# Last level of the blocked triangular inverse regrouped by tile pair and head parity, with part of its copies moved to GpSimd

A Trainium2 kernel in raw Bass, reviewed for correctness before it was run.

## The reference

~~~python
import jax, jax.numpy as jnp
from jax import lax
import numpy as np
D_MODEL = 1024
BATCH = 1
SEQ = 2048
DEPTH = 1
CHUNK = 64
EPS = 1e-6
GDN_HEADS = 4
GDN_DK = 128
GDN_DV = 128
GDN_QK_W = GDN_HEADS * GDN_DK
GDN_V_W = GDN_HEADS * GDN_DV
CONV_WIDTH = 4
CONV_CH = 2 * GDN_QK_W + GDN_V_W
ATTN_Q_HEADS = 8
ATTN_KV_HEADS = 2
ATTN_GROUP = ATTN_Q_HEADS // ATTN_KV_HEADS
ATTN_HEAD_DIM = 64
ATTN_Q_W = ATTN_Q_HEADS * ATTN_HEAD_DIM
ATTN_KV_W = ATTN_KV_HEADS * ATTN_HEAD_DIM
WINDOW = 128
WINDOW_CHUNKS = WINDOW // CHUNK
MIX_W = GDN_V_W + ATTN_Q_W
D_FF = 4 * D_MODEL
IN_SIZES = [GDN_QK_W, GDN_QK_W, GDN_V_W, GDN_V_W, GDN_HEADS, GDN_HEADS, ATTN_Q_W, ATTN_KV_W, ATTN_KV_W]
IN_COLS = sum(IN_SIZES)
IN_SPLITS = [sum(IN_SIZES[:i + 1]) for i in range(len(IN_SIZES) - 1)]
kernel_name = 'hybrid_gdn_swa_streaming_block'
def _rmsnorm(x, w):
    xf = x.astype(jnp.float32)
    y = xf * lax.rsqrt(jnp.mean(xf * xf, axis=-1, keepdims=True) + EPS)
    return (y * w.astype(jnp.float32)).astype(x.dtype)
def _l2norm(x):
    return x * lax.rsqrt(jnp.sum(x * x, axis=-1, keepdims=True) + EPS)
def _causal_conv(x, w):
    return lax.conv_general_dilated(
        x, w[:, None, :].astype(x.dtype), window_strides=(1,),
        padding=[(CONV_WIDTH - 1, 0)], dimension_numbers=('NWC', 'WIO', 'NWC'),
        feature_group_count=x.shape[-1])
def _gated_delta_rule(q, k, v, g, beta):
    f32 = jnp.float32
    B, S, H, DK = q.shape
    DV = v.shape[-1]
    n = S // CHUNK
    q = _l2norm(q.astype(f32)) * (DK ** -0.5)
    k = _l2norm(k.astype(f32))
    v = v.astype(f32)
    def chunks(t):
        return t.reshape(B, n, CHUNK, H, -1).transpose(0, 3, 1, 2, 4)
    q, k, v = chunks(q), chunks(k), chunks(v)
    g = g.astype(f32).reshape(B, n, CHUNK, H).transpose(0, 3, 1, 2)
    beta = beta.astype(f32).reshape(B, n, CHUNK, H).transpose(0, 3, 1, 2)
    gc = jnp.cumsum(g, axis=-1)
    idx = jnp.arange(CHUNK)
    incl = idx[:, None] >= idx[None, :]
    strict = idx[:, None] > idx[None, :]
    decay = jnp.exp(jnp.where(incl, gc[..., :, None] - gc[..., None, :], -jnp.inf))
    kb = k * beta[..., None]
    a = jnp.where(strict, jnp.einsum('bhncd,bhnsd->bhncs', kb, k) * decay, 0.0)
    lower = a + jnp.eye(CHUNK, dtype=f32)
    u = lax.linalg.triangular_solve(lower, v * beta[..., None], left_side=True,
                                    lower=True, unit_diagonal=True)
    w = lax.linalg.triangular_solve(lower, kb * jnp.exp(gc)[..., None], left_side=True,
                                    lower=True, unit_diagonal=True)
    qk = jnp.einsum('bhncd,bhnsd->bhncs', q, k) * decay
    q_dec = q * jnp.exp(gc)[..., None]
    k_dec = k * jnp.exp(gc[..., -1:] - gc)[..., None]
    g_last = jnp.exp(gc[..., -1])
    xs = tuple(jnp.moveaxis(t, 2, 0) for t in (qk, q_dec, k_dec, u, w, g_last))
    def step(state, inp):
        qk_i, q_dec_i, k_dec_i, u_i, w_i, gl_i = inp
        v_new = u_i - jnp.einsum('bhcd,bhde->bhce', w_i, state)
        o = (jnp.einsum('bhcd,bhde->bhce', q_dec_i, state)
             + jnp.einsum('bhcs,bhse->bhce', qk_i, v_new))
        state = state * gl_i[..., None, None] + jnp.einsum('bhcd,bhce->bhde', k_dec_i, v_new)
        return state, o
    state0 = jnp.zeros((B, H, DK, DV), f32)
    _, o = lax.scan(step, state0, xs)
    return o.transpose(1, 0, 3, 2, 4).reshape(B, S, H, DV)
def _banded(t):
    P = WINDOW_CHUNKS - 1
    n = t.shape[1]
    tp = jnp.pad(t, [(0, 0), (P, 0)] + [(0, 0)] * (t.ndim - 2))
    return jnp.concatenate([tp[:, o:o + n] for o in range(WINDOW_CHUNKS)], axis=2)
def _sliding_window_attention(q, k, v, sinks, q_norm_w, k_norm_w):
    f32 = jnp.float32
    B, S, _, d = q.shape
    n = S // CHUNK
    P = WINDOW_CHUNKS - 1
    WC = WINDOW_CHUNKS * CHUNK
    q = _rmsnorm(q, q_norm_w)
    k = _rmsnorm(k, k_norm_w)
    qc = q.reshape(B, n, CHUNK, ATTN_KV_HEADS, ATTN_GROUP, d)
    kb = _banded(k.reshape(B, n, CHUNK, ATTN_KV_HEADS, d))
    vb = _banded(v.reshape(B, n, CHUNK, ATTN_KV_HEADS, d))
    s = jnp.einsum('bnqhgd,bnkhd->bnhgqk', qc, kb).astype(f32) * (d ** -0.5)
    qi = jnp.arange(CHUNK)[:, None]
    kj = jnp.arange(WC)[None, :]
    dist = jnp.abs(qi + P * CHUNK - kj).astype(f32)
    slopes = jnp.exp2(-8.0 * jnp.arange(1, ATTN_Q_HEADS + 1, dtype=f32) / ATTN_Q_HEADS)
    slopes = slopes.reshape(ATTN_KV_HEADS, ATTN_GROUP)
    s = s - slopes[:, :, None, None] * dist
    chunk_idx = jnp.arange(n)[:, None]
    valid = (chunk_idx - P + kj // CHUNK) >= 0
    s = jnp.where(valid[None, :, None, None, None, :], s, -jnp.inf)
    sink = sinks.astype(f32).reshape(ATTN_KV_HEADS, ATTN_GROUP)[None, None, :, :, None, None]
    m = jnp.maximum(jnp.max(s, axis=-1, keepdims=True), sink)
    p = jnp.exp(s - m)
    p = p / (jnp.sum(p, axis=-1, keepdims=True) + jnp.exp(sink - m))
    o = jnp.einsum('bnhgqk,bnkhd->bnqhgd', p.astype(v.dtype), vb)
    return o.reshape(B, S, ATTN_Q_W)
def setup_inputs(seed: int = 0) -> dict:
    key = jax.random.key(seed)
    ks = jax.random.split(key, 16)
    f32 = jnp.float32
    x = jax.random.normal(ks[0], (BATCH, SEQ, D_MODEL), f32)
    norm1_w = 1.0 + 0.02 * jax.random.normal(ks[1], (DEPTH, D_MODEL), f32)
    w_in = jax.random.normal(ks[2], (DEPTH, D_MODEL, IN_COLS), f32) * D_MODEL ** -0.5
    conv_w = jax.random.normal(ks[3], (DEPTH, CONV_WIDTH, CONV_CH), f32) * CONV_WIDTH ** -0.5
    a_log = jnp.log(jax.random.uniform(ks[4], (DEPTH, GDN_HEADS), f32, minval=1.0, maxval=16.0))
    dt = jnp.exp(jax.random.uniform(ks[5], (DEPTH, GDN_HEADS), f32,
                                    minval=float(np.log(1e-3)), maxval=float(np.log(1e-1))))
    dt_bias = dt + jnp.log(-jnp.expm1(-dt))
    gdn_norm_w = 1.0 + 0.02 * jax.random.normal(ks[6], (DEPTH, GDN_DV), f32)
    q_norm_w = 1.0 + 0.02 * jax.random.normal(ks[7], (DEPTH, ATTN_HEAD_DIM), f32)
    k_norm_w = 1.0 + 0.02 * jax.random.normal(ks[8], (DEPTH, ATTN_HEAD_DIM), f32)
    sinks = 0.5 * jax.random.normal(ks[9], (DEPTH, ATTN_Q_HEADS), f32)
    w_out = jax.random.normal(ks[10], (DEPTH, MIX_W, D_MODEL), f32) * MIX_W ** -0.5
    norm2_w = 1.0 + 0.02 * jax.random.normal(ks[11], (DEPTH, D_MODEL), f32)
    w1 = jax.random.normal(ks[12], (DEPTH, D_MODEL, D_FF), f32) * D_MODEL ** -0.5
    w2 = jax.random.normal(ks[13], (DEPTH, D_FF, D_MODEL), f32) * D_FF ** -0.5
    return {'x': x, 'norm1_w': norm1_w, 'w_in': w_in, 'conv_w': conv_w, 'a_log': a_log,
            'dt_bias': dt_bias, 'gdn_norm_w': gdn_norm_w, 'q_norm_w': q_norm_w,
            'k_norm_w': k_norm_w, 'sinks': sinks, 'w_out': w_out, 'norm2_w': norm2_w,
            'w1': w1, 'w2': w2}
def reference(x, norm1_w, w_in, conv_w, a_log, dt_bias, gdn_norm_w, q_norm_w, k_norm_w,
              sinks, w_out, norm2_w, w1, w2):
    f32 = jnp.float32
    B, S, _ = x.shape
    for l in range(DEPTH):
        h = _rmsnorm(x, norm1_w[l])
        proj = h @ w_in[l]
        gq, gk, gv, gz, gb, ga, aq, ak, av = jnp.split(proj, IN_SPLITS, axis=-1)
        qkv = jax.nn.silu(_causal_conv(jnp.concatenate([gq, gk, gv], axis=-1), conv_w[l]))
        cq, ck, cv = jnp.split(qkv, [GDN_QK_W, 2 * GDN_QK_W], axis=-1)
        beta = jax.nn.sigmoid(gb.astype(f32))
        g = -jnp.exp(a_log[l].astype(f32)) * jax.nn.softplus(ga.astype(f32) + dt_bias[l].astype(f32))
        o_gdn = _gated_delta_rule(cq.reshape(B, S, GDN_HEADS, GDN_DK),
                                  ck.reshape(B, S, GDN_HEADS, GDN_DK),
                                  cv.reshape(B, S, GDN_HEADS, GDN_DV), g, beta)
        z = gz.astype(f32).reshape(B, S, GDN_HEADS, GDN_DV)
        o_gdn = (o_gdn * lax.rsqrt(jnp.mean(o_gdn * o_gdn, axis=-1, keepdims=True) + EPS)
                 * gdn_norm_w[l].astype(f32) * jax.nn.silu(z))
        o_gdn = o_gdn.astype(x.dtype).reshape(B, S, GDN_V_W)
        o_attn = _sliding_window_attention(
            aq.reshape(B, S, ATTN_Q_HEADS, ATTN_HEAD_DIM),
            ak.reshape(B, S, ATTN_KV_HEADS, ATTN_HEAD_DIM),
            av.reshape(B, S, ATTN_KV_HEADS, ATTN_HEAD_DIM),
            sinks[l], q_norm_w[l], k_norm_w[l])
        mix = jnp.concatenate([o_gdn, o_attn.astype(x.dtype)], axis=-1)
        x = x + mix @ w_out[l]
        h2 = _rmsnorm(x, norm2_w[l])
        x = x + jnp.square(jax.nn.relu(h2 @ w1[l])) @ w2[l]
    return x
_drawn_inputs = setup_inputs
def setup_inputs(seed=0):
    import zlib
    import numpy as np
    out = dict(_drawn_inputs(seed))
    spreads = {}
    factors = {'norm1_w': 3.592,
     'gdn_norm_w': 6.614,
     'q_norm_w': 8.0,
     'k_norm_w': 8.0,
     'sinks': 6.464,
     'norm2_w': 10.592}
    for name, (base, spread) in spreads.items():
        noise = np.random.default_rng([zlib.crc32(name.encode()), seed]).standard_normal(out[name].shape)
        drawn = base * np.exp(spread * noise) if base else spread * noise
        out[name] = __import__('jax').numpy.asarray(drawn.astype(out[name].dtype))
    for name, factor in factors.items():
        out[name] = (out[name] * factor).astype(out[name].dtype)
    return out
~~~

## The kernel before

This version passed the check below.

Parts that the change does not touch are left out, as marked.

~~~python
import math
from contextlib import ExitStack
import numpy as np
import concourse.bass as bass
from concourse import mybir
F32 = mybir.dt.float32
F32R = mybir.dt.float32r
ALU = mybir.AluOpType
ACT = mybir.ActivationFunctionType
AX = mybir.AxisListType
P = 128
D = 1024
SEQ = 2048
TOK = 512
GROUPS = SEQ // TOK
TILES = TOK // P
KT = D // P
HEADS = 4
PAIRS = 4
STEPS = 8
HD = 64
BLOCK = 16
QUADS = 4
EARLY = 3
LEVELS = 3
EPS = 1e-6
Q_SCALE = P * EPS ** 0.5
NEG = -1e30
CONV, GATE = 12, 4
U_BA, U_CONV, U_AV, U_AK, U_AQ, U_Z = 0, 1, 13, 14, 15, 19
U_PAD, U_OUT, U_MLP = 23, 24, 32
UNITS = 96
NORMS = 5
SLOTS = 4
XPARTS = 4
C_N1, C_N2, C_CONV, C_GN, C_QN, C_KN, C_ALOG, C_DT, C_BLK, C_SINK = 0, 8, 16, 64, 65, 66, 67, 68, 69, 71
C_SGN = C_SINK + 2 * PAIRS
N_PAR = C_SGN + 1
K_ID, K_ONE, K_MEAN, K_MEANX, K_HALF, K_CAUS, K_LEV = 0, 1, 2, 3, 4, 5, 6
N_CONST = K_LEV + 1
# ... lines 41 to 45 left out
def build(nc, x, w, par, con, bias, out):
    with ExitStack() as ctx:
        def sb(name, shape, dt=F32, scope=ctx):
            return scope.enter_context(nc.sbuf_tensor(name, shape, dt))
        def signal(name, per_group, credit=0, step=1):
            return Signal(ctx.enter_context(nc.semaphore(name)), per_group, credit, step)
# ... lines 52 to 122 left out
        row_copy = nc.dram_tensor("row_copy", (HEADS, TOK), F32, kind="Internal").ap()
        ps = ctx.enter_context(nc.psum_tensor("ps", [P, 8, 512], F32))
        SC, PT, OV, NS, A0 = 0, 2, 3, 1, 6
        GRAM, KQ = 4, 0
        VROW, KROW = 2, 3
        ROWT = NS
        def lev(t):
            return 4 + t
        def outb(t, k):
# ... lines 132 to 134 left out
        I = cst[:, K_ID, :]
        R = slice(0, 2 * HEADS)
        X, E, U, L = (rw[R, i] for i in range(4))
        def wide(v):
            return v.unsqueeze(2).to_broadcast([P, HEADS, P])
        LB, GC, NB, BIAS, DGC, EGC, CB, CD, SS, LSS, VB, EGL = (slice(4 * i, 4 * i + 4) for i in range(12))
        MAX, NMAX, SUM, SEXP, RDEN, SNK = (slice(4 * i, 4 * i + 4) for i in range(6))
        def flat(m):
            return m.rearrange("p h c -> p (h c)")
        def chunk(e):
            return slice(HD * e, HD * e + HD)
        def first_half(m, l):
# ... lines 147 to 153 left out
        def mix(t):
            return ti[:, 2 + t % 2]
        def by_block(m):
            return m.rearrange("p (i b x) -> p i b x", b=2, x=BLOCK)
        def quadrant(n):
            return slice(32 * n, 32 * n + 32)
        def quad(m, rows, n):
            return m[rows][:, :, :, quadrant(n % 2)].rearrange("j s h (b i) -> j i b (s h)", b=2)
        def slot(t):
            return 2 * (t % 2) + t // 2
        def across(e, t):
            return chunk((e + t) % 2)
        PAIRED = ((0, 1), (2, 3))
        t_blk, x_blk = (ti[:, 2 * n:2 * n + 2].rearrange("p t h c -> p (t h c)").rearrange(
            "p (s h c) -> p s h c", s=TILES, h=HEADS) for n in range(2))
        late_first = list(range(EARLY, KT)) + list(range(EARLY))
        def early(m, k):
            return m[:, 16 - EARLY + k]
        diag_in = flat(xi[:, 0])
        diag_ti, diag_xi = (pts[:, n].rearrange("p e k -> p (e k)") for n in range(2))
        diag_turned = ss[:, 0].rearrange("p e k -> p (e k)")
        def blocks(m, b):
            return m[:, 0:17 * BLOCK].rearrange("p (m x) -> p m x", x=34 * b)[:, :, 0:2 * b * BLOCK].rearrange(
                "p m (r c) -> p m r c", c=BLOCK)
        def row_tile(t):
# ... lines 179 to 181 left out
        par_loaded = ctx.enter_context(nc.semaphore("par_loaded"))
        mean_loaded = ctx.enter_context(nc.semaphore("mean_loaded"))
        const_loaded = ctx.enter_context(nc.semaphore("const_loaded"))
        bias_loaded = ctx.enter_context(nc.semaphore("bias_loaded"))
        init_done = ctx.enter_context(nc.semaphore("init_done"))
        init_act = ctx.enter_context(nc.semaphore("init_act"))
# ... lines 188 to 195 left out
        y_stored = signal("y_stored", KT, step=16)
        xs_free = signal("xs_free", 1, credit=1)
        tb_zeroed = ctx.enter_context(nc.semaphore("tb_zeroed"))
        blk_in = signal("blk_in", 1)
        blk_ext = signal("blk_ext", 4)
        packed = signal("packed", QUADS * TILES)
        blk_out = signal("blk_out", 2)
        ti_put = signal("ti_put", QUADS // 2)
        ti_added = signal("ti_added", QUADS // 2)
        xi_put = signal("xi_put", 2 * QUADS)
        blk = signal("blk", 19)
        zeroed = signal("zeroed", 2)
        N1, N2 = ({n: signal(f"{n}{i}", c) for n, c in
                   (("sq_ready", KT), ("acc_ready", KT), ("mean_done", 1), ("rt_ln", 1), ("rt_ready", 1),
                    ("hh_ready", KT), ("h_ready", KT))} for i in (1, 2))
        ht_ready = signal("ht_ready", KT)
        early_hi = signal("early_hi", EARLY)
        early_lo = signal("early_lo", EARLY)
        raw_ready = signal("raw_ready", 3 * CONV, credit=6)
        tap_done = signal("tap_done", 4 * CONV)
        silu_done = signal("silu_done", CONV, credit=2)
        z_ready = signal("z_ready", GATE)
        copied = signal("copied", 6)
        half_ready = ctx.enter_context(nc.semaphore("half_ready"))
        nsq_full = signal("nsq_full", NORMS)
# ... lines 221 to 232 left out
        B = {n: signal(n, TILES) for n in
# ... lines 234 to 244 left out
        A = {n: signal(n, STEPS) for n in
# ... lines 246 to 256 left out
        def _(sp):
            def load(u, s, dst_wait=None):
                sp.dma_start(stage[:, s], w[u].rearrange("p (k m) -> p k m", k=KT)).then_inc(w_loaded[s].sem, 16)
            sp.dma_start(prm[:], par).then_inc(par_loaded, 16)
            sp.dma_start(cst[:, K_MEANX], con[:, K_MEANX]).then_inc(mean_loaded, 16)
            sp.wait_ge(next_loaded[1].sem, next_loaded[1].after(0, 1))
            def next_slots(g, i, r):
# ... lines 264 to 272 left out
        def _(pool):
# ... lines 274 to 281 left out
            for part in (slice(0, K_MEANX), slice(K_MEANX + 1, N_CONST)):
                pool.dma_start(cst[:, part], con[:, part]).then_inc(const_loaded, 16)
            pool.wait_ge(unit_done.sem, unit_done.after(0, 1))
            pool.dma_start(bia[:], bias.rearrange("p (v j e k) -> p v j e k", v=2, j=2, e=2)).then_inc(bias_loaded, 16)
            with pool.Fori(0, GROUPS) as g:
                def wt(s, t):
                    pool.wait_ge(s.sem, s.after(g, t + 1))
                def probabilities(n):
                    pool.wait_ge(A["rden"].sem, A["rden"].after(g, n + 1))
                    nc.gpsimd.tensor_tensor(pp[:, n % 2], pp[:, n % 2],
                                            att[:, n % 2, RDEN].unsqueeze(2).to_broadcast([P, 4, P]),
                                            ALU.mult).then_inc(A["p_ready"].sem, 1)
                pool.wait_ge(row_dve.sem, row_dve.after(g, row_dve.per_group))
                pool.nop(nofuse=True)
                pool.dma_start(row_copy, row[HEADS:2 * HEADS, :]).then_inc(row_saved.sem, 16)
                pool.wait_ge(row_saved.sem, row_saved.after(g, 1))
                pool.nop(nofuse=True)
                pool.dma_start(rowb[:], row_copy.unsqueeze(0).to_broadcast([P, HEADS, TOK])).then_inc(row_spread.sem, 16)
                for t in range(TILES):
                    q_tile = qkvz[:, 0:4, t * P:t * P + P]
                    wt(B["egl"], t)
                    wt(B["q2_r"], t)
                    wt(B["p_kq"], t)
                    nc.gpsimd.tensor_tensor(q_tile, q_tile, eg[:, t % 2], ALU.mult).then_inc(B["qd_r"].sem, 1)
                    k_tile = qkvz[:, 4:8, t * P:t * P + P]
                    wt(B["p_kt"], t)
                    nc.gpsimd.tensor_tensor(k_tile, k_tile, eg[:, t % 2], ALU.mult).then_inc(B["ks_r"].sem, 1)
                pool.wait_ge(normed.sem, normed.after(g, NORMS + 1))
                pool.nop(nofuse=True)
                nc.gpsimd.memset(ti[:], 0.0).then_inc(zeroed.sem, 1)
                pool.wait_ge(blk_in.sem, blk_in.after(g, 1))
                pool.nop(nofuse=True)
                nc.gpsimd.memset(xi[:], 0.0).then_inc(zeroed.sem, 1)
                pool.wait_ge(zeroed.sem, zeroed.after(g, 2))
                pool.wait_ge(blk_out.sem, blk_out.after(g, 2))
                pool.nop(nofuse=True)
                for n in range(QUADS):
                    r = quadrant(n)
                    nc.gpsimd.tensor_copy(
                        quad(x_blk[:, 0:2], r, n).rearrange("j i b x -> j x b i"),
                        by_block(diag_xi[r])[:, :, :, 0:2 * HEADS].rearrange("j i b x -> j x b i")).then_inc(xi_put.sem, 1)
                pool.wait_ge(xi_put.sem, xi_put.after(g, QUADS))
                pool.nop(nofuse=True)
                for n in range(QUADS):
                    r = quadrant((n + 2) % QUADS)
                    nc.gpsimd.tensor_copy(
                        quad(x_blk[:, 2:4], r, n).rearrange("j i b x -> j x b i"),
                        by_block(diag_xi[quadrant(n)])[:, :, :, 2 * HEADS:].rearrange("j i b x -> j x b i")).then_inc(xi_put.sem, 1)
                pool.wait_ge(xi_put.sem, xi_put.after(g, 2 * QUADS))
                for n in range(STEPS):
                    probabilities(n)
                pool.wait_ge(B["p_oo"].sem, B["p_oo"].after(g, TILES))
                pool.nop(nofuse=True)
                for part in (slice(0, 2), slice(6, KT)):
                    pool.dma_start(xs[:, part], x[g, :, part]).then_inc(x_edge.sem, 16)
                pool.wait_ge(B["o2"].sem, B["o2"].after(g, TILES))
                pool.nop(nofuse=True)
                pool.dma_start(xs[:, 2:6], x[g, :, 2:6]).then_inc(x_mid.sem, 16)
                pool.wait_ge(unit_done.sem, unit_done.after(g, U_MLP + 32 + 16))
                pool.nop(nofuse=True)
                load_next((g + 1) % GROUPS)
                for m in range(KT):
                    pool.wait_ge(res.sem, res.after(g, 2 * KT + m + 1))
# ... lines 345 to 354 left out
        def _(act):
            def split_hi(g, u, n=0, k=KT):
# ... lines 357 to 359 left out
                act.wait_ge(unit_done.sem, unit_done.after(g, u + (n - 1)))
                act.copy(w_h[:, b, 0:k], stage[:, s, 0:k]).then_inc(w_hi.sem, 1)
            def square(N, g, k, src):
                if k >= 2:
# ... lines 364 to 374 left out
            def n1_high(g, k):
                act.wait_ge(ht_ready.sem, ht_ready.after(g, k + 1))
                act.copy(h_h[:, k], ht[:, k % 2]).then_inc(N1["hh_ready"].sem, 1)
            act.wait_ge(par_loaded, 16)
            act.wait_ge(init_done, 1)
# ... lines 380 to 389 left out
            act.wait_ge(const_loaded, 32)
            act.copy(k_half[:], cst[:, K_HALF, :]).then_inc(half_ready, 1)
            with act.Fori(0, GROUPS) as g:
                split_hi(g, 0, 1)
# ... lines 394 to 407 left out
                def conv_input(i, s, split=True):
                    if split:
                        split_hi(g, i * 4, s + 2)
                    act.wait_ge(unit_done.sem, unit_done.after(g, i * 4 + s + 2))
                    act.copy(raw[:, s % 2, 3:], ps[:, A0 + (s + 1) % 2, :]).then_inc(raw_ready.sem, 1)
                    act.copy(raw[:, s % 2, 0:3], tail[:, i * 4 + s, :]).then_inc(raw_ready.sem, 1)
                    act.wait_ge(raw_ready.sem, raw_ready.after(g, (i * 4 + s) * 3 + 2))
                    act.nop(nofuse=True)
                    act.copy(tail[:, i * 4 + s, :], ps[:, A0 + (s + 1) % 2, TOK - 3:]).then_inc(raw_ready.sem, 1)
                for s in range(4):
                    conv_input(0, s, s > 0)
# ... lines 419 to 437 left out
                def norm_hi(n):
# ... lines 439 to 441 left out
                    act.nop(nofuse=True)
                    act.activation(nq_h[:, n % 2], aq[:, n - 1] if n else akr[:], ACT.Square).then_inc(nsq_hi.sem, 1)
                def norm_root(n):
                    act.wait_ge(nsum_done.sem, nsum_done.after(g, n + 1))
# ... lines 446 to 450 left out
                def decay(t):
# ... lines 452 to 456 left out
                    wt(B["eg_r"], t)
                    act.copy(sm[:, t, EGL].unsqueeze(2), eg[:, a, :, P - 1:P]).then_inc(B["egl"].sem, 1)
                def key_log(t):
                    wt(B["ssk"], t)
# ... lines 461 to 478 left out
                def pack(t):
                    wt(B["at_r"], t)
                    act.nop(nofuse=True)
                    for n in range(QUADS):
                        r = quadrant(n)
                        act.copy(by_block(diag_in[r])[:, :, :, HEADS * slot(t):HEADS * slot(t) + HEADS].rearrange("j i b h -> j h b i"),
                                 at_[r, t][:, :, r].rearrange("j h (b i) -> j h b i", b=2)).then_inc(packed.sem, 1)
                def tile(t):
                    decay(t)
# ... lines 488 to 491 left out
                act.wait_ge(unit_done.sem, unit_done.after(g, U_AV + 1))
                act.copy(avr[:, 0:HD], avr[:, TOK:]).then_inc(vt_ready.sem, 1)
                act.wait_ge(vt_ready.sem, vt_ready.after(g, 1))
                act.copy(avr[:, HD:], ps[:, A0 + 1, :]).then_inc(copied.sem, 1)
                tile(0)
                split_hi(g, CONV, U_AQ - CONV)
                pack(0)
                act.wait_ge(unit_done.sem, unit_done.after(g, U_AK + 1))
                act.copy(akr[:], ps[:, A0, :]).then_inc(copied.sem, 1)
                norm_hi(0)
                tile(1)
                split_hi(g, CONV, U_AQ + 1 - CONV)
                pack(1)
                for j in range(PAIRS):
                    act.wait_ge(unit_done.sem, unit_done.after(g, U_AQ + j + 1))
                    act.copy(aq[:, j], ps[:, A0 + (U_AQ + j) % 2, :]).then_inc(copied.sem, 1)
                    norm_hi(j + 1)
                    if j < 2:
# ... lines 510 to 514 left out
                    if j == 3:
                        act.wait_ge(vt_sum.sem, vt_sum.after(g, 1))
                        act.copy(vt[:].rearrange("p c t k -> p c (t k)"), ps[:, PT:PT + 2, :]).then_inc(vt_ready.sem, 1)
                split_hi(g, CONV, U_Z + 2 - CONV)
                norm_root(PAIRS)
                act.preload_act_table_set("silu_and_others")
                for m in range(GATE):
# ... lines 522 to 525 left out
                    if m == 2:
                        act.wait_ge(blk_out.sem, blk_out.after(g, 1))
                        act.wait_ge(zeroed.sem, zeroed.after(g, 1))
                        act.nop(nofuse=True)
                        for n in range(QUADS // 2):
# ... lines 531 to 537 left out
                    act.wait_ge(A["nmax"].sem, A["nmax"].after(g, n + 1))
                    for i in range(4):
                        act.activation(pp[:, b, i], ss[:, b, i], ACT.Exp, bias=att[:, b, NMAX][:, i:i + 1],
                                       accum_out=att[:, b, SUM][:, i:i + 1])
                    act.wait_ge(A["snk"].sem, A["snk"].after(g, n + 1))
                    act.activation(att[:, b, SEXP], att[:, b, SNK], ACT.Exp).then_inc(A["es_r"].sem, 1)
                def pt_copy(n):
                    act.wait_ge(A["p_pt"].sem, A["p_pt"].after(g, n + 1))
                    act.copy(pts[:, n % 2], heads(PT)).then_inc(A["ptc"].sem, 1)
                def att_out(t):
                    act.wait_ge(p_ov.sem, p_ov.after(g, t + 1))
                    act.copy(h_h[:, 4:8, t * P:t * P + P], heads(OV)).then_inc(ahi.sem, 1)
                def flip(l, t):
                    act.wait_ge(p_x.sem, p_x.after(g, l * TILES + t + 1))
                    if l == 0:
                        act.copy(x_blk[:, slot(t)], ps[:, lev(t), 0:HEADS * HD].rearrange("p (h c) -> p h c", h=HEADS)
                                 ).then_inc(x_ready.sem, 1)
                    else:
                        if t == 0:
                            act.wait_ge(zeroed.sem, zeroed.after(g, 2))
                        act.copy(xi[64:P, t, :, 64:P], ps[64:P, lev(t), 0:HEADS * HD].rearrange("p (h c) -> p h c", h=HEADS)
                                 ).then_inc(x_ready.sem, 1)
                def corner(t):
                    act.wait_ge(p_u.sem, p_u.after(g, 2 * TILES + t + 1))
                    act.copy(xi[0:64, t].rearrange("p h (e c) -> p e h c", e=2),
                             ps[0:64, lev(t), :].rearrange("p (e h c) -> p e h c", e=2, h=HEADS)).then_inc(x_ready.sem, 1)
                def v_copy(t):
                    wt(B["p_vv"], t)
                    act.copy(v_new(t), heads(outb(t, 1))).then_inc(B["vnc"].sem, 1)
                def out_square(t):
                    wt(B["p_oo"], t)
                    act.activation(at_[:, t], heads(outb(t, 0)), ACT.Square).then_inc(B["osq_r"].sem, 1)
                def out_root(t):
                    wt(B["p_on"], t)
                    act.activation(o_root(t), heads(outb(t, 1)), ACT.Ln, bias=eps[:, 1:2]).then_inc(B["oln"].sem, 1)
                    wt(B["oln"], t)
                    act.activation(o_root(t), o_root(t), ACT.Exp, scale=-0.5).then_inc(B["orr"].sem, 1)
                def mix_hi(t):
                    wt(B["o2"], t)
                    act.copy(h_h[:, 0:4, t * P:t * P + P], mix(t)).then_inc(B["mhi"].sem, 1)
                exps(0)
                for t in range(TILES):
                    flip(0, t)
                exps(1)
                pt_copy(0)
                exps(2)
                for t in range(TILES):
                    flip(1, t)
                pt_copy(1)
                exps(3)
                att_out(0)
                for t in range(2):
                    corner(t)
                pt_copy(2)
                for t in range(2, 4):
                    corner(t)
                exps(4)
                pt_copy(3)
                v_copy(0)
                att_out(1)
                exps(5)
                pt_copy(4)
                out_square(0)
                split_hi(g, CONV, U_OUT - CONV)
                exps(6)
                v_copy(1)
                out_root(0)
                pt_copy(5)
# ... lines 606 to 634 left out
                for n, k in enumerate(late_first):
# ... lines 636 to 641 left out
                    if n == KT - EARLY - 1:
                        split_hi(g, U_MLP, 1)
                def up(half, i, s, first=False):
                    n = i * 4 + (half * 16 + s)
                    if first:
# ... lines 647 to 673 left out
        def _(dve):
# ... lines 675 to 681 left out
            def rows_low(g, n):
                own(w_lo, g, n + 1)
                cols = slice(HD, HD + 2 * HEADS)
                dve.tensor_copy(w_h[:, 0, :, cols], w_l[:, 0, :, cols].bitcast(F32)).then_inc(ba_lo.sem, 1)
            def acc_add(N, g, k):
                dve.wait_ge(N["sq_ready"].sem, N["sq_ready"].after(g, k + 1))
# ... lines 688 to 730 left out
            with dve.Fori(0, GROUPS) as g:
# ... lines 732 to 878 left out
                def scatter():
# ... lines 880 to 889 left out
                    split_lo(g, CONV, U_Z + 3 - CONV)
                    dve.wait_ge(zeroed.sem, zeroed.after(g, 1))
                    own(blk_out, g, 1)
                    for n in range(QUADS // 2, QUADS):
# ... lines 894 to 959 left out
                    dve.tensor_tensor(att[:, b, RDEN], att[:, b, SUM], att[:, b, SEXP], ALU.add).then_inc(A["den_r"].sem, 1)
                    own(A["den_r"], g, n + 1)
                    dve.reciprocal(att[:, b, RDEN], att[:, b, RDEN]).then_inc(A["rden"].sem, 1)
                def att_out(t):
                    tile = slice(t * P, t * P + P)
                    dve.wait_ge(ahi.sem, ahi.after(g, t + 1))
                    dve.tensor_tensor(h_l[:, 4:8, tile], heads(OV), h_h[:, 4:8, tile].bitcast(F32),
                                      ALU.subtract).then_inc(alo.sem, 1)
                def mask(l, t):
                    dve.wait_ge(p_y.sem, p_y.after(g, l * TILES + t + 1))
                    if l == 0 and t == 0:
                        wt(B["ks_r"], TILES - 1)
                    if l < LEVELS - 1:
                        m = dve.tensor_tensor(dl[:, t, 0:P].rearrange("p (h c) -> p h c", h=HEADS),
                                              ps[:, lev(t), 0:P].rearrange("p (h c) -> p h c", h=HEADS),
                                              cst_lev(cst, l).unsqueeze(1).to_broadcast([P, HEADS, HD // 2]), ALU.mult)
                    else:
                        m = dve.tensor_copy(dl[64:P, t], ps[64:P, lev(t), 0:256])
                    m.then_inc(y_ready.sem, 1)
                def pass_pad():
                    dve.wait_ge(w_hi.sem, w_hi.after(g, U_PAD + 1))
                    own(w_lo, g, U_PAD)
                    dve.sem_inc(w_lo.sem, 1)
                def extend(l, t):
                    dve.wait_ge(p_u.sem, p_u.after(g, l * TILES + t + 1))
                    b = BLOCK << l
                    tc = t_blk[:, slot(t)].rearrange("p h (n two b) -> p h n two b", two=2, b=b)[:, :, :, 0, :]
                    u = ps[:, lev(t), 256:256 + P].rearrange("p (h n b) -> p h n b", h=HEADS, b=b)
                    dve.tensor_tensor(tc, u, tc, ALU.add).then_inc(t_ready.sem, 1)
                def residual(t):
                    wt(B["p_ks"], t)
                    dve.tensor_tensor(resid(t), qkvz[:, 8:12, t * P:t * P + P], heads(outb(t, 0)),
# ... lines 992 to 999 left out
                def out_square(t):
                    wt(B["osq_r"], t)
                    wt(B["q2_r"], t)
                    dve.tensor_tensor(at_[:, t], at_[:, t], q2[:, t], ALU.add).then_inc(B["osq2"].sem, 1)
                def gated(t):
                    wt(B["orr"], t)
# ... lines 1006 to 1016 left out
                    wt(B["mhi"], t)
                    dve.tensor_tensor(h_l[:, 0:4, tile], mix(t), h_h[:, 0:4, tile].bitcast(F32),
                                      ALU.subtract).then_inc(B["mlo"].sem, 1)
                pass_pad()
                scores(0)
                maximum(0)
                for t in range(TILES):
                    mask(0, t)
                for t in range(TILES):
                    extend(0, t)
                scores(1)
                softmax(0)
                maximum(1)
                for t in range(TILES):
                    mask(1, t)
                scores(2)
                maximum(2)
                softmax(1)
                for t in range(TILES):
                    extend(1, t)
                softmax(2)
                scores(3)
                maximum(3)
                mask(2, 0)
                mask(2, 1)
                softmax(3)
                for t in range(2, 4):
                    mask(2, t)
                scores(4)
                maximum(4)
                att_out(0)
                residual(0)
                softmax(4)
                scores(5)
                maximum(5)
                scores(6)
                att_out(1)
                new_state(0)
                softmax(5)
                maximum(6)
# ... lines 1057 to 1102 left out
                for n, k in enumerate(late_first):
# ... lines 1104 to 1109 left out
                    if n == KT - EARLY - 1:
                        split_lo(g, U_MLP, 1)
                def up(half, i, s, first=False):
                    n = i * 4 + (half * 16 + s)
                    u = i * 4 + (U_MLP + 32 * half)
# ... lines 1115 to 1160 left out
        def _(pe):
            def mm(o, a, b, start=True, stop=True):
                return pe.matmul(o, a, b, start=start, stop=stop)
            def unit(g, u, n, bank, rhs, start=True, stop=True, first=None, order=range(KT)):
# ... lines 1165 to 1168 left out
                for k in order:
# ... lines 1170 to 1173 left out
                    last = mm(o, w_l[:, b, k], r_h(k), False, stop and k == order[-1])
                last.then_inc(unit_done.sem, 1)
            hid = (lambda k: h_h[:, k], lambda k: h_l[:, k])
            pe.wait_ge(mean_loaded, 16)
# ... lines 1178 to 1184 left out
            with pe.Fori(0, GROUPS) as g:
# ... lines 1186 to 1210 left out
                def wt(s, t):
                    pe.wait_ge(s.sem, s.after(g, t + 1))
                def four(o, f, sig):
                    for h in range(HEADS):
                        last = f(o[:, h], h)
                    last.then_inc(sig.sem, 1)
                def part(i, t):
                    return qkvz[:, 4 * i:4 * i + 4, t * P:t * P + P]
# ... lines 1219 to 1238 left out
                for t in range(TILES):
                    last = pe.transpose(ps[:, ROWT, 64 * t:64 * t + 64], row[0:64, t * P:t * P + P], cst[0:64, K_ID, 0:64])
                last.then_inc(B1["p_rowt"].sem, 1)
                tile_products(0)
                pe.wait_ge(raw_ready.sem, raw_ready.after(g, 3 * CONV))
                unit(g, CONV, U_AK - CONV, A0, hid)
                tile_products(1)
                for j in range(PAIRS):
# ... lines 1247 to 1251 left out
                    if j == 3:
                        wt(B["vb_r"], TILES - 1)
                        wt(B["kd_r"], TILES - 1)
                        for c in range(2):
                            for t in range(TILES):
                                at = t * P + HD * c
                                last = pe.transpose(heads(PT + c)[:, t], avr[:, at:at + P], I)
                        last.then_inc(vt_sum.sem, 1)
                def sc(n):
                    t, pairs = n // 2, range(2 * (n % 2), 2 * (n % 2) + 2)
                    if n:
# ... lines 1263 to 1268 left out
                    for i, j in enumerate(pairs):
                        for c in range(2):
                            at, own = t * P + HD * c, slice(HD * c, HD * c + HD)
                            for e in range(2):
                                r = slice(HD * e, HD * e + HD)
                                last = mm(ps[own, SC + e, i * P:i * P + P], aq[r, j, at:at + HD], kn[r, at:at + P])
                    last.then_inc(A["p_sc"].sem, 1)
                for m in range(GATE):
                    if m < 2:
# ... lines 1278 to 1287 left out
                last = pe.transpose(ps[:, PT, 0:P], I, I)
                last.then_inc(unit_done.sem, 1)
                def pt(n):
                    pe.wait_ge(A["p_ready"].sem, A["p_ready"].after(g, n + 1))
                    if n:
                        pe.wait_ge(A["ptc"].sem, A["ptc"].after(g, n))
                    four(heads(PT), lambda o, i: pe.transpose(o, pp[:, n % 2, i], I), A["p_pt"])
                def ov(n):
# ... lines 1296 to 1307 left out
                    if n % 2:
                        last.then_inc(p_ov.sem, 1)
                def masked(l, pair):
                    if l:
                        pe.wait_ge(x_ready.sem, x_ready.after(g, (l - 1) * TILES + pair[1] + 1))
                    if l == 0 and pair[0] == 0:
                        pe.wait_ge(ti_put.sem, ti_put.after(g, QUADS // 2))
# ... lines 1315 to 1319 left out
                    for h in range(HEADS):
                        for e in range(2):
                            for t in pair:
                                o = ps[across(e, t), lev(t), 32 * h:32 * h + 32].rearrange("p (n b) -> p n b", b=BLOCK << l)
                                last = mm(o, at_[chunk(e), t, h, chunk(e)], first_half(t_blk[chunk(e), slot(t), h], l))
                                if h == HEADS - 1 and e:
                                    last.then_inc(p_y.sem, 1)
                def update(l, pair):
                    pe.wait_ge(y_ready.sem, y_ready.after(g, l * TILES + pair[1] + 1))
                    if l == 0 and pair[0] == 0:
                        pe.wait_ge(xi_put.sem, xi_put.after(g, 2 * QUADS))
                    pe.nop(nofuse=True)
                    for h in range(HEADS):
                        for e in range(2):
                            for t in pair:
                                r = across(e, t)
                                last = mm(ps[chunk(e), lev(t), 256 + 32 * h:288 + 32 * h], x_blk[r, slot(t), h],
                                          dl[r, t, 32 * h:32 * h + 32])
                                if h == HEADS - 1 and e:
                                    last.then_inc(p_u.sem, 1)
                def turn(l, pair):
                    pe.wait_ge(t_ready.sem, t_ready.after(g, l * TILES + pair[1] + 1))
                    pe.nop(nofuse=True)
                    for h in range(HEADS):
                        for e in range(2):
                            for t in pair:
                                r = chunk(e)
                                o = across(e, t) if l == 0 else r
                                last = mm(ps[o, lev(t), HD * h:HD * h + HD], t_blk[r, slot(t), h], cst[r, K_ID, r])
                                if h == HEADS - 1 and e:
                                    last.then_inc(p_x.sem, 1)
                def corner_masked(t):
                    pe.wait_ge(x_ready.sem, x_ready.after(g, (LEVELS - 2) * TILES + t + 1))
                    pe.nop(nofuse=True)
                    four(ps[64:P, lev(t), 0:256].rearrange("p (h c) -> p h c", h=HEADS),
                         lambda o, h: mm(o, at_[0:64, t, h, 64:P], t_blk[0:64, slot(t), h]), p_y)
                def corner_update(t):
                    pe.wait_ge(y_ready.sem, y_ready.after(g, (LEVELS - 1) * TILES + t + 1))
                    pe.nop(nofuse=True)
                    four(ps[0:64, lev(t), 256:512].rearrange("p (h c) -> p h c", h=HEADS),
                         lambda o, h: mm(o, dl[64:P, t, 64 * h:64 * h + 64], xi[64:P, t, h, 64:P]), p_u)
                def key_states(t):
                    wt(B["ks_r"], t)
                    pe.wait_ge(x_ready.sem, x_ready.after(g, (LEVELS - 1) * TILES + 2 * (t % 2) + 1))
                    if t:
                        pe.wait_ge(s_ready.sem, s_ready.after(g, t * HEADS))
                    if t >= 2:
                        wt(B["o1"], t - 2)
                    four(heads(outb(t, 0)), lambda o, h: mm(o, part(1, t)[:, h], state[:, t % 2, h]), B["p_ks"])
                def values(t):
                    wt(B["res_r"], t)
                    pe.wait_ge(x_ready.sem, x_ready.after(g, LEVELS * TILES))
                    if t >= 2:
                        wt(B["oln"], t - 2)
                    four(heads(outb(t, 1)), lambda o, h: mm(o, xi[:, t, h], resid(t)[:, h]), B["p_vv"])
                def state_sum(t):
                    wt(B["vnc"], t)
                    four(heads(outb(t, 1)), lambda o, h: mm(o, part(3, t)[:, h], v_new(t)[:, h]), B["p_su"])
                def tile_out(t):
                    wt(B["qd_r"], t)
                    wt(B["res_r"], t)
                    o = heads(outb(t, 0))
                    for h in range(HEADS):
                        mm(o[:, h], state[:, t % 2, h], part(0, t)[:, h], True, False)
                        last = mm(o[:, h], v_new(t)[:, h], qk[:, t, h], False, True)
                    last.then_inc(B["p_oo"].sem, 1)
                def out_mean(t):
                    wt(B["osq2"], t)
                    pe.wait_ge(s_ready.sem, s_ready.after(g, (t + 1) * HEADS))
                    mm(ps[:, outb(t, 1), :], cst[:, K_MEAN, :], flat(at_[:, t])).then_inc(B["p_on"].sem, 1)
                for pair in PAIRED:
                    masked(0, pair)
                sc(1)
                for pair in PAIRED:
                    update(0, pair)
                for pair in PAIRED:
                    turn(0, pair)
                for pair in PAIRED:
                    masked(1, pair)
                sc(2)
                pt(0)
                for pair in PAIRED:
                    update(1, pair)
                sc(3)
                ov(0)
                for pair in PAIRED:
                    turn(1, pair)
                pt(1)
                for t in range(TILES):
                    corner_masked(t)
                ov(1)
                sc(4)
                pt(2)
                for t in range(TILES):
                    corner_update(t)
                key_states(0)
                pt(3)
                ov(2)
                sc(5)
                values(0)
                ov(3)
                sc(6)
                pt(4)
                state_sum(0)
                tile_out(0)
                key_states(1)
                ov(4)
# ... lines 1427 to 1461 left out
                for m in range(2):
                    out_part(m, (0, 1, 2, 3), False, True).then_inc(unit_done.sem, 1)
                for m in range(2, KT):
                    pe.wait_ge(res.sem, res.after(g, m - 1))
# ... lines 1466 to 1503 left out
                for half in range(2):
# ... lines 1505 to 1512 left out
                    for quarter in range(2):
# ... lines 1514 to 1516 left out
                        if half and quarter == 0:
                            mean(N1, g + 1)
def cst_lev(cst, l):
    return cst[:, K_LEV, 64 * l:64 * l + HD // 2]
def convw(prm, m, j):
# ... lines 1522 to 1591 left out
def kernel(x, norm1_w, w_in, conv_w, a_log, dt_bias, gdn_norm_w, q_norm_w, k_norm_w, sinks, w_out, norm2_w, w1, w2):
# ... lines 1593 to 1606 left out
    ins = [nc.dram_tensor(n, a.shape, F32, kind="ExternalInput").ap() for n, a in arrays.items()]
    out = nc.dram_tensor("out", (GROUPS, P, KT, TOK), F32, kind="ExternalOutput").ap()
# ... lines 1609 to 1612 left out
~~~

## The change

The 64-wide corner level of the 128×128 inverse is reorganised so that its small matmuls use both row halves and both column halves of the PE array, with each row half writing its own PSUM bank. Heads of even and odd parity go to different partition halves. One DVE copy, one ScalarE copy and one group of corner copies then serve two tiles at once. The transposed lower blocks stay in the spent `x_blk` as matmul operands, and GpSimd carries them into `xi` off the critical path. The engine programs are reordered so that this level runs earlier among the attention steps.

~~~diff
--- before.py
+++ after.py
@@ -162,8 +162,12 @@
         def slot(t):
             return 2 * (t % 2) + t // 2
         def across(e, t):
             return chunk((e + t) % 2)
+        def from_rows(pair, e, turned):
+            return ps[:, lev(pair[e]), 0 if turned else 256:][:, 0:256].rearrange("p (x c) -> p x c", c=HD)
+        def of_parity(pair, odd, cols):
+            return xi[0:64, pair[0]:pair[0] + 2, :, cols].rearrange("p t (j two) c -> p two (t j) c", two=2)[:, odd]
         PAIRED = ((0, 1), (2, 3))
         t_blk, x_blk = (ti[:, 2 * n:2 * n + 2].rearrange("p t h c -> p (t h c)").rearrange(
             "p (s h c) -> p s h c", s=TILES, h=HEADS) for n in range(2))
         late_first = list(range(EARLY, KT)) + list(range(EARLY))
@@ -204,8 +208,9 @@
         ti_added = signal("ti_added", QUADS // 2)
         xi_put = signal("xi_put", 2 * QUADS)
         blk = signal("blk", 19)
         zeroed = signal("zeroed", 2)
+        low_put = signal("low_put", 2)
         N1, N2 = ({n: signal(f"{n}{i}", c) for n, c in
                    (("sq_ready", KT), ("acc_ready", KT), ("mean_done", 1), ("rt_ln", 1), ("rt_ready", 1),
                     ("hh_ready", KT), ("h_ready", KT))} for i in (1, 2))
         ht_ready = signal("ht_ready", KT)
@@ -328,8 +333,17 @@
                         quad(x_blk[:, 2:4], r, n).rearrange("j i b x -> j x b i"),
                         by_block(diag_xi[quadrant(n)])[:, :, :, 2 * HEADS:].rearrange("j i b x -> j x b i")).then_inc(xi_put.sem, 1)
                 pool.wait_ge(xi_put.sem, xi_put.after(g, 2 * QUADS))
                 for n in range(STEPS):
+                    if n == 3:
+                        pool.wait_ge(x_ready.sem, x_ready.after(g, 2 * TILES))
+                        pool.wait_ge(A["p_ready"].sem, A["p_ready"].after(g, n))
+                        pool.nop(nofuse=True)
+                        for odd in range(2):
+                            nc.gpsimd.tensor_copy(xi[64:P, :, :, 64:P].rearrange("p t (j two) c -> p two t j c", two=2)[:, 1 - odd],
+                                                  x_blk[chunk(1 - odd), :, 0:2]).then_inc(low_put.sem, 1)
+                            pool.wait_ge(low_put.sem, low_put.after(g, odd + 1))
+                            pool.nop(nofuse=True)
                     probabilities(n)
                 pool.wait_ge(B["p_oo"].sem, B["p_oo"].after(g, TILES))
                 pool.nop(nofuse=True)
                 for part in (slice(0, 2), slice(6, KT)):
@@ -546,22 +560,26 @@
                     act.copy(pts[:, n % 2], heads(PT)).then_inc(A["ptc"].sem, 1)
                 def att_out(t):
                     act.wait_ge(p_ov.sem, p_ov.after(g, t + 1))
                     act.copy(h_h[:, 4:8, t * P:t * P + P], heads(OV)).then_inc(ahi.sem, 1)
-                def flip(l, t):
-                    act.wait_ge(p_x.sem, p_x.after(g, l * TILES + t + 1))
-                    if l == 0:
-                        act.copy(x_blk[:, slot(t)], ps[:, lev(t), 0:HEADS * HD].rearrange("p (h c) -> p h c", h=HEADS)
-                                 ).then_inc(x_ready.sem, 1)
-                    else:
-                        if t == 0:
-                            act.wait_ge(zeroed.sem, zeroed.after(g, 2))
-                        act.copy(xi[64:P, t, :, 64:P], ps[64:P, lev(t), 0:HEADS * HD].rearrange("p (h c) -> p h c", h=HEADS)
-                                 ).then_inc(x_ready.sem, 1)
-                def corner(t):
-                    act.wait_ge(p_u.sem, p_u.after(g, 2 * TILES + t + 1))
-                    act.copy(xi[0:64, t].rearrange("p h (e c) -> p e h c", e=2),
-                             ps[0:64, lev(t), :].rearrange("p (e h c) -> p e h c", e=2, h=HEADS)).then_inc(x_ready.sem, 1)
+                def flip(t):
+                    act.wait_ge(p_x.sem, p_x.after(g, t + 1))
+                    act.copy(x_blk[:, slot(t)], ps[:, lev(t), 0:HEADS * HD].rearrange("p (h c) -> p h c", h=HEADS)
+                             ).then_inc(x_ready.sem, 1)
+                def keep_low(pair):
+                    act.wait_ge(p_x.sem, p_x.after(g, TILES + pair[1] + 1))
+                    act.copy(x_blk[:, pair[0]:pair[0] + 2, 0:2].rearrange("p t j c -> p t (j c)"),
+                             from_rows(pair, 1, True).rearrange("p (t j) c -> p t (j c)", t=2)).then_inc(x_ready.sem, 2)
+                def corner(pair):
+                    if pair[0] == 0:
+                        act.wait_ge(zeroed.sem, zeroed.after(g, 2))
+                    act.wait_ge(p_u.sem, p_u.after(g, 2 * TILES + pair[1] + 1))
+                    act.nop(nofuse=True)
+                    for turned in (True, False):
+                        cols = slice(0, 64) if turned else slice(64, P)
+                        act.copy(of_parity(pair, 0, cols), from_rows(pair, 0, turned)[0:64])
+                    act.copy(of_parity(pair, 1, slice(0, 64)), from_rows(pair, 0, True)[64:P])
+                    act.copy(of_parity(pair, 1, slice(64, P)), from_rows(pair, 1, False)[0:64]).then_inc(x_ready.sem, 2)
                 def v_copy(t):
                     wt(B["p_vv"], t)
                     act.copy(v_new(t), heads(outb(t, 1))).then_inc(B["vnc"].sem, 1)
                 def out_square(t):
@@ -576,22 +594,20 @@
                     wt(B["o2"], t)
                     act.copy(h_h[:, 0:4, t * P:t * P + P], mix(t)).then_inc(B["mhi"].sem, 1)
                 exps(0)
                 for t in range(TILES):
-                    flip(0, t)
+                    flip(t)
                 exps(1)
                 pt_copy(0)
+                for pair in PAIRED:
+                    keep_low(pair)
                 exps(2)
-                for t in range(TILES):
-                    flip(1, t)
                 pt_copy(1)
                 exps(3)
                 att_out(0)
-                for t in range(2):
-                    corner(t)
+                corner(PAIRED[0])
                 pt_copy(2)
-                for t in range(2, 4):
-                    corner(t)
+                corner(PAIRED[1])
                 exps(4)
                 pt_copy(3)
                 v_copy(0)
                 att_out(1)
@@ -968,15 +984,16 @@
                 def mask(l, t):
                     dve.wait_ge(p_y.sem, p_y.after(g, l * TILES + t + 1))
                     if l == 0 and t == 0:
                         wt(B["ks_r"], TILES - 1)
-                    if l < LEVELS - 1:
-                        m = dve.tensor_tensor(dl[:, t, 0:P].rearrange("p (h c) -> p h c", h=HEADS),
-                                              ps[:, lev(t), 0:P].rearrange("p (h c) -> p h c", h=HEADS),
-                                              cst_lev(cst, l).unsqueeze(1).to_broadcast([P, HEADS, HD // 2]), ALU.mult)
-                    else:
-                        m = dve.tensor_copy(dl[64:P, t], ps[64:P, lev(t), 0:256])
+                    m = dve.tensor_tensor(dl[:, t, 0:P].rearrange("p (h c) -> p h c", h=HEADS),
+                                          ps[:, lev(t), 0:P].rearrange("p (h c) -> p h c", h=HEADS),
+                                          cst_lev(cst, l).unsqueeze(1).to_broadcast([P, HEADS, HD // 2]), ALU.mult)
                     m.then_inc(y_ready.sem, 1)
+                def corner_mask(pair):
+                    dve.wait_ge(p_y.sem, p_y.after(g, (LEVELS - 1) * TILES + pair[1] + 1))
+                    dve.tensor_copy(dl[:, pair[0]:pair[0] + 2, 0:P], from_rows(pair, 0, False).rearrange("p (t j) c -> p t (j c)", t=2)
+                                    ).then_inc(y_ready.sem, 2)
                 def pass_pad():
                     dve.wait_ge(w_hi.sem, w_hi.after(g, U_PAD + 1))
                     own(w_lo, g, U_PAD)
                     dve.sem_inc(w_lo.sem, 1)
@@ -1025,24 +1042,22 @@
                 for t in range(TILES):
                     extend(0, t)
                 scores(1)
                 softmax(0)
+                for t in range(TILES):
+                    mask(1, t)
                 maximum(1)
                 for t in range(TILES):
-                    mask(1, t)
+                    extend(1, t)
                 scores(2)
                 maximum(2)
                 softmax(1)
-                for t in range(TILES):
-                    extend(1, t)
+                for pair in PAIRED:
+                    corner_mask(pair)
                 softmax(2)
                 scores(3)
                 maximum(3)
-                mask(2, 0)
-                mask(2, 1)
                 softmax(3)
-                for t in range(2, 4):
-                    mask(2, t)
                 scores(4)
                 maximum(4)
                 att_out(0)
                 residual(0)
@@ -1336,29 +1351,42 @@
                                 last = mm(ps[chunk(e), lev(t), 256 + 32 * h:288 + 32 * h], x_blk[r, slot(t), h],
                                           dl[r, t, 32 * h:32 * h + 32])
                                 if h == HEADS - 1 and e:
                                     last.then_inc(p_u.sem, 1)
-                def turn(l, pair):
-                    pe.wait_ge(t_ready.sem, t_ready.after(g, l * TILES + pair[1] + 1))
+                def turn(pair):
+                    pe.wait_ge(t_ready.sem, t_ready.after(g, pair[1] + 1))
                     pe.nop(nofuse=True)
                     for h in range(HEADS):
                         for e in range(2):
                             for t in pair:
                                 r = chunk(e)
-                                o = across(e, t) if l == 0 else r
-                                last = mm(ps[o, lev(t), HD * h:HD * h + HD], t_blk[r, slot(t), h], cst[r, K_ID, r])
+                                last = mm(ps[across(e, t), lev(t), HD * h:HD * h + HD], t_blk[r, slot(t), h], cst[r, K_ID, r])
                                 if h == HEADS - 1 and e:
                                     last.then_inc(p_x.sem, 1)
-                def corner_masked(t):
-                    pe.wait_ge(x_ready.sem, x_ready.after(g, (LEVELS - 2) * TILES + t + 1))
+                def turn_apart(pair):
+                    pe.wait_ge(t_ready.sem, t_ready.after(g, TILES + pair[1] + 1))
                     pe.nop(nofuse=True)
-                    four(ps[64:P, lev(t), 0:256].rearrange("p (h c) -> p h c", h=HEADS),
-                         lambda o, h: mm(o, at_[0:64, t, h, 64:P], t_blk[0:64, slot(t), h]), p_y)
-                def corner_update(t):
-                    pe.wait_ge(y_ready.sem, y_ready.after(g, (LEVELS - 1) * TILES + t + 1))
+                    for n, t in enumerate(pair):
+                        for j in range(2):
+                            for e in range(2):
+                                for odd in range(2):
+                                    last = mm(from_rows(pair, e, True)[chunk(odd), 2 * n + j], t_blk[chunk(e), slot(t), 2 * j + odd],
+                                              cst[chunk(e), K_ID, chunk(e)])
+                        last.then_inc(p_x.sem, 1)
+                def corner_masked(pair):
+                    for n, t in enumerate(pair):
+                        for h in range(HEADS):
+                            last = mm(from_rows(pair, 0, False)[chunk(h % 2), 2 * n + h // 2], at_[0:64, t, h, 64:P], t_blk[0:64, slot(t), h])
+                        last.then_inc(p_y.sem, 1)
+                def corner_update(pair):
+                    pe.wait_ge(y_ready.sem, y_ready.after(g, (LEVELS - 1) * TILES + pair[1] + 1))
+                    pe.wait_ge(x_ready.sem, x_ready.after(g, TILES + pair[1] + 1))
                     pe.nop(nofuse=True)
-                    four(ps[0:64, lev(t), 256:512].rearrange("p (h c) -> p h c", h=HEADS),
-                         lambda o, h: mm(o, dl[64:P, t, 64 * h:64 * h + 64], xi[64:P, t, h, 64:P]), p_u)
+                    for n, t in enumerate(pair):
+                        for h in range(HEADS):
+                            r, j = chunk(h % 2), h // 2
+                            last = mm(from_rows(pair, h % 2, False)[0:64, 2 * n + j], dl[r, t, HD * j:HD * j + HD], x_blk[r, t, j])
+                        last.then_inc(p_u.sem, 1)
                 def key_states(t):
                     wt(B["ks_r"], t)
                     pe.wait_ge(x_ready.sem, x_ready.after(g, (LEVELS - 1) * TILES + 2 * (t % 2) + 1))
                     if t:
@@ -1368,8 +1396,10 @@
                     four(heads(outb(t, 0)), lambda o, h: mm(o, part(1, t)[:, h], state[:, t % 2, h]), B["p_ks"])
                 def values(t):
                     wt(B["res_r"], t)
                     pe.wait_ge(x_ready.sem, x_ready.after(g, LEVELS * TILES))
+                    if t == 0:
+                        pe.wait_ge(low_put.sem, low_put.after(g, 2))
                     if t >= 2:
                         wt(B["oln"], t - 2)
                     four(heads(outb(t, 1)), lambda o, h: mm(o, xi[:, t, h], resid(t)[:, h]), B["p_vv"])
                 def state_sum(t):
@@ -1392,27 +1422,27 @@
                 sc(1)
                 for pair in PAIRED:
                     update(0, pair)
                 for pair in PAIRED:
-                    turn(0, pair)
+                    turn(pair)
                 for pair in PAIRED:
                     masked(1, pair)
                 sc(2)
                 pt(0)
                 for pair in PAIRED:
                     update(1, pair)
-                sc(3)
                 ov(0)
                 for pair in PAIRED:
-                    turn(1, pair)
+                    turn_apart(pair)
+                for pair in PAIRED:
+                    corner_masked(pair)
+                sc(3)
                 pt(1)
-                for t in range(TILES):
-                    corner_masked(t)
                 ov(1)
+                for pair in PAIRED:
+                    corner_update(pair)
                 sc(4)
                 pt(2)
-                for t in range(TILES):
-                    corner_update(t)
                 key_states(0)
                 pt(3)
                 ov(2)
                 sc(5)
~~~

## The check

The check is the build for the chip, then a run in the instruction-level simulator with its race detector on. The run must end, and the outputs must be finite and agree with the reference within bounds. The ways it can end:

A. it passes
B. a data race: two accesses to the same memory (SBUF, PSUM or DRAM) that nothing orders, a PSUM bank conflict among them
C. a semaphore race: a wait that different increments can meet, or an increment or clear that is not ordered with a wait and can change what the wait sees
D. deadlock or hang: instructions wait on each other for ever, whether the build finds the cycle, the simulator stops, or the run times out
E. NaN or inf turns up in an output or on the way
F. wrong values: finite, but they differ from the reference by more than the check allows
G. a read of memory that was never written or still holds another tile's data, or an access out of bounds
H. the build refuses the kernel: no space, an operand or instruction that the hardware rules do not allow, or a check of the builder such as low-precision accumulation
I. the chip stops the program with an error

## The review, before the run

**Banks and row groups.** `from_rows(pair, e, ...)` selects bank `lev(pair[e])`, so pair (0,1) uses banks 4 and 5 and pair (2,3) uses 6 and 7.
- `turn_apart` reads rows `chunk(e)` and writes bank `lev(pair[e])`.
- `corner_masked` reads rows 0:64 and writes bank `lev(pair[0])`.
- `corner_update` reads rows `chunk(h % 2)` and writes bank `lev(pair[h % 2])`.

No bank × quadrant is therefore written from two row tiles at once. The Trainium skill's PSUM page names that as a collision.

**PE against DVE and ScalarE in PSUM.**
- `turn_apart` waits `t_ready` at 6 or 8, so `extend(1, ·)` has finished with the pair's banks.
- `corner_masked` has no wait. It follows both `turn_apart` calls, so `t_ready` 8 covers it, and it writes banks 4 and 6 while `keep_low` reads 5 and 7.
- `corner_update` waits for `corner_mask` (`y_ready` 10/12) and `keep_low` (`x_ready` 6/8) before it overwrites columns 256:512.
- `key_states(0)` waits for 9, now met by the jump from 8 to 10, when banks 4 and 5 are both read. `key_states(1)` waits for 11, met at 12.

Clearing written-bits with `start=True` leaves the turned data in columns 0:256, which `corner` reads later.

**Counts per group.**
- `x_ready`: 4 flips + 2+2 `keep_low` + 2+2 `corner` = 12.
- `y_ready`: 4+4+2+2 = 12.
- `p_y` and `p_u`: 4+4+4 = 12 each. `p_x`: 8. `low_put`: 2.

These equal the old totals where the signal existed. Each visible signal is raised by one engine. Only the final copy in `corner` signals, the pattern `exps` already relies on.

**Reuse of `x_blk`.** `keep_low((0,1))` overwrites slots 0 and 1, which held tiles 0 and 2, so `update(1, (2,3))` must be over. It is: both `update(1, ·)` calls precede `turn_apart` in PE order, and `keep_low` waits on the latter's `p_x`. GpSimd reads `x_blk` after `x_ready` 8. The next known writer is `mix(t)`, in `gated`, downstream of `values(0)`, which waits `low_put` 2.

**Least trusted place.** `residual(0)` writes `resid(0)` after `p_ks(0)`, and nothing orders that after GpSimd's new read of `x_blk`. If the hidden `resid` lay in `ti[:, 2:4]`, this would be a race. `mix` already owns that half, and the other half of `ti` is free by then, so an overlap is unlikely.

**`xi`.** GpSimd writes `[64:P, ..., 64:P]` after its own memset; ScalarE writes `[0:64]` after `zeroed` 2. They are disjoint. `values` waits for both. The lower-left zeros survive.

**Indices.** Head `2j+odd` sits at partitions `chunk(odd)`, column block `2n+j`. `dl[r, t, HD*j:...]` and `x_blk[r, t, j]` use the same head and the absolute tile. `of_parity` merges `(t j)` with strides 512 and 256, which compose. The product is (A10·T00)ᵀ·T11ᵀ, as before. Every PSUM word read has been written.

**Progress.** DVE's `mask(1)` before `maximum(1)` needs `masked(1)`, which needs only the flips. `extend(1)` needs `update(1)`, behind `pt(0)`, which needs `softmax(0)`, earlier on DVE. `ov(0)` needs `pt_copy(0)` after `exps(1)`, fed by `maximum(1)`. `corner_mask` needs nothing after `corner_masked`, and PE issues that before `sc(3)`. GpSimd's stop before `probabilities(3)` needs `keep_low`, which precedes `exps(2)`. `values(0)` comes after all of these. No cycle.

**Builder rules.** The copies shift 64 partitions between starts 0 and 64, and GpSimd already shifted quadrants. `dl` with `x_blk` and `t_blk` with `cst` already met in matmuls. The increment of 2 on compute instructions is new in the visible code, and one semaphore is added; both leave a small build risk.

Chances: A 86%, B 5%, C 1%, D 2%, E 0.5%, F 2%, G 0.5%, H 2.5%, I 0.5%.

Forecast: A.

## The result

The version passed the check. It also gave the right result on a Trainium2 chip.

## Why

No run with a part left out is shown, so what follows is reading, consistent with the clean simulator pass with the race detector on and the right result on a Trainium2 chip. Each slip named below is not run.

**PSUM banks.** `from_rows(pair, e, turned)` always picks bank `lev(pair[e])`, that is 4 and 5 for pair (0,1), and 6 and 7 for pair (2,3). `turn_apart` sends row half `e` to bank `lev(pair[e])`, and `corner_update` sends row half `chunk(h % 2)` to bank `lev(pair[h % 2])`. No two row tiles share a bank and quadrant, which is the collision the Trainium skill's PSUM page describes.

`corner_masked` has no wait of its own. It comes after both `turn_apart` calls, so `t_ready` is at 8 and `extend(1, ·)` has read all four banks. It writes banks 4 and 6, while `keep_low` may be reading 5 and 7. With index 1 in place of `from_rows(pair, 0, False)`, the PE could write a bank that ScalarE is reading.

**Data kept beside new data.** `corner_masked` and `corner_update` write columns 256:512 while the turned blocks stay in columns 0:256 for `corner`. By the same page, starting a group clears written-bits and not data, and `corner` writes nothing to PSUM.

**`x_blk` used again.** `slot(t)` is 0, 2, 1, 3 for tiles 0 to 3, and `keep_low((0, 1))` overwrites slots 0 and 1, the old operands of tiles 0 and 2. It waits for `p_x` at 6, raised by `turn_apart`, and both `update(1, pair)` calls precede that on PE. Had `update` and `turn_apart` alternated pair by pair, `update(1, (2, 3))` could have read slot 1 after the overwrite.

`corner_update` waits for `x_ready` at 6 or 8. That orders its read of the new `x_blk` and its overwrite of bank 5 or 7 after `keep_low`.

**Counts.** `x_ready` goes 4 flips, +2, +2, +2, +2, which makes 12. `y_ready`, `p_y` and `p_u` also reach 12, `p_x` 8 and `low_put` 2. `key_states(0)` waits for 9, met only when `corner((0, 1))` lifts 8 to 10. Its other three copies raise nothing and precede the signalling copy in ScalarE's in-order stream.

**`xi`.** GpSimd fills the lower right quarter and ScalarE the upper half, both after the memset. `values(0)` waits for `low_put` at 2. The visible order already implies this, since `pt(3)` precedes it on PE and needs the fourth `p_ready`, which GpSimd raises after its `low_put` waits.

**Progress.** GpSimd stops at `if n == 3:` for `x_ready` at 8. On PE, `pt(0)` comes before `turn_apart`, and it needs only the first `p_ready`. With the stop at `n == 0`, GpSimd would wait at the stop before `probabilities(0)`. PE would wait in `pt(0)` for that `p_ready` before `turn_apart`, and ScalarE would wait for `pt(0)` in `pt_copy(0)`, which stands before `keep_low`, a cycle.

**Indices.** Head `2j+odd` of tile `pair[n]` lies at `chunk(odd)`, block `2n+j`, in the outputs of `turn_apart` and `corner_masked`, and at `chunk(odd)`, tile `pair[n]`, block `j`, in `dl` and the new `x_blk`. `corner_update` puts its product at 0:64 of the bank chosen by parity, and `of_parity` selects heads by `odd` with `(t j)` in the same order. Reading odd heads' product from bank `pair[0]` in `corner` would give finite wrong values.

**Not settled.** `outb`, `resid`, `v_new` and some waits of `sc` and `ov` are left out. The clean race report says that `resid(0)` does not collide with GpSimd's read of `x_blk`, but not whether placement or a hidden wait is the reason.

## On a chip

A simulator pass need not show real timing: the Trainium skill's GPSIMD page says that Pool instructions in sequence are no barrier between the Q7 cores, and one of the two new copies crosses from partitions 0:64 to 64:128. In the code, the waits for `zeroed` and `xi_put` order the earlier Pool writes of `xi` and `x_blk` before the copies, the `p_ready` and `low_put` waits set the copies apart from the Pool instructions around them, and the reported right result on a Trainium2 chip agrees. How often it was run, and whether it became faster, rests on nothing shown.

## The review in hindsight

The forecast of A was right. What decided it was working out, for each matmul, row half against bank, together with the step "both `update(1, ·)` calls precede `turn_apart` in PE order", which closed the reuse of `x_blk`.

The place named as least trusted, `residual(0)` against GpSimd's read of `x_blk`, was a fair one: no visible line orders the two, and the definition of `resid` is left out. The review kept a chance for B there instead of claiming it closed, and the run showed no conflict.

One thing was left unsaid. The ordering of `values(0)` after GpSimd's copies does not hang on the `low_put` wait alone, because `pt(3)` stands earlier on PE and waits for the `p_ready` that GpSimd raises after those copies. The progress argument for the stop at `n == 3` was right but brief; naming `pt(0)` as the reason why the stop must not come before `probabilities(0)` would have made it checkable.

## What to carry to other kernels

When a spent buffer gets a new use, list the old readers by slot, not by tile, and find the signal that comes after the last of them in engine order. When matmuls are spread over row halves, write down row half, bank and quadrant for each, and set these beside every copy that may be reading at that time. When signals are merged into steps of two, recheck each threshold that falls between the steps. When one engine's loop gains a stop, follow what the other engines need from that loop's trips after the stop before they can meet the stop's wait.
